# A change to a kernel

A Trainium2 kernel in raw Bass. Each change is traced through the code before it is run; then its result is given, and at the end why.

## The inputs

From the reference program:

~~~python
D_MODEL = 1024
BATCH = 1
SEQ = 256
DEPTH = 1
HEAD_DIM = 64
MIX_WIDTH = D_MODEL
A_WIDTH = MIX_WIDTH // 2
B_WIDTH = MIX_WIDTH - A_WIDTH
A_HEADS = A_WIDTH // HEAD_DIM
B_HEADS = B_WIDTH // (2 * HEAD_DIM)
DIL_PATTERNS = ((128, 1), (512, 4), (2048, 16))
BAND_BLOCK = 128
Q_BLOCK = 128
N_EXPERTS = 32
TOP_K = 4
D_FF = D_MODEL
SWIGLU_LIMIT = 7.0
SWIGLU_ALPHA = 1.702
MOE_BLOCK = 128
RMS_EPS = 1e-6
ATTN_SCALE = HEAD_DIM ** -0.5
IN_SIZES = (A_WIDTH, A_WIDTH, A_WIDTH, B_WIDTH, B_WIDTH, B_WIDTH)
IN_WIDTH = sum(IN_SIZES)
IN_SPLITS = tuple(int(v) for v in np.cumsum(IN_SIZES)[:-1])
DEPTH_2 = 2
GRID_W = 64
CTX_LEN = 256
N_Q_HEADS = 8
N_KV_HEADS = 2
GQA_GROUP = N_Q_HEADS // N_KV_HEADS
HEAD_DIM_2 = 128
ATTN_WIDTH = N_Q_HEADS * HEAD_DIM_2
KV_WIDTH = N_KV_HEADS * HEAD_DIM_2
ROPE_THETA = 10000.0
ROPE_FREQS = HEAD_DIM_2 // 4
ATTN_SCALE_2 = 1.0 / math.sqrt(HEAD_DIM_2)
GMLP_WIDTH = D_MODEL
GMLP_GROUPS = 4
GMLP_GROUP_DIM = GMLP_WIDTH // GMLP_GROUPS
def setup_inputs(seed=0):
    out = dict(first_inputs(seed))
    for name, value in second_inputs(seed + 1).items():
        if name != "x":
            out[name + "_2"] = value
    return out
def setup_inputs(seed=0):
    import zlib
    import numpy as np
    out = dict(_drawn_inputs(seed))
    spreads = {}
    factors = {'norm1_g': 2.817,
     'a_q_norm_g': 8.0,
     'a_k_norm_g': 8.0,
     'b_q_norm_g': 5.135,
     'b_k_norm_g': 4.755,
     'lambda_q1': 8.0,
     'lambda_q2': 2.914,
     'diff_norm_g': 4.555,
     'b_router': 4.59,
     'b_gate_up': 8.0,
     'b_down': 8.0,
     'ctx_2': 3.116,
     'q_norm_g_2': 8.0,
     'k_norm_g_2': 8.0,
     'conv_b_2': 7.909,
     'conv_norm_b_2': 8.0}
    for name, (base, spread) in spreads.items():
        noise = np.random.default_rng([zlib.crc32(name.encode()), seed]).standard_normal(out[name].shape)
        drawn = base * np.exp(spread * noise) if base else spread * noise
        out[name] = jnp.asarray(drawn.astype(out[name].dtype))
    for name, factor in factors.items():
        out[name] = (out[name] * factor).astype(out[name].dtype)
    return out
~~~

## The kernel

This version passes the check below. Parts that the changes do not touch are left out, as marked.

~~~python
from contextlib import ExitStack, contextmanager
import numpy as np
import concourse.bass as bass
from concourse import mybir
F32 = mybir.dt.float32
I32 = mybir.dt.int32
U32 = mybir.dt.uint32
ALU = mybir.AluOpType
ACT = mybir.ActivationFunctionType
AX = mybir.AxisListType.X
P = 128
D = 1024
KD = D // P
SEQ = 256
# ... lines 15 to 17 left out
NE, TOPK = 32, 4
# ... lines 19 to 25 left out
CPE = 12
# ... lines 27 to 32 left out
TAPS = 31
PADT = TAPS // 2
SEGW = SEQ + 2 * PADT
# ... lines 36 to 49 left out
HEAVY = ([("cg", k) for k in range(KD)] + [("qkv", i) for i in range(6)] + [("gu", i) for i in range(4)]
# ... lines 51 to 56 left out
def _place():
# ... lines 58 to 60 left out
    after = {("cg", 0): [("h", 3)], ("gu", 0): [("turn", 5)], ("qkv", 4): [("turn", 0)], ("qkv", 5): [("turn", 2)],
# ... lines 62 to 80 left out
        now = 10 * e + MOMENT[w]
        ready = lambda s: all(done.get(d, now) <= now - (14 if s == ("mu",) else 2) for d in after.get(s, []))
        if w in "AB":
            slots = 2 * (NBLK - START) - 1
            quota = -(-(2 * (e - START) + (w == "B")) * len(HEAVY) // (slots + 2))
            if heavy and ready(heavy[0]) and len(HEAVY) - len(heavy) < quota:
                place[e, w] = heavy.pop(0)
                done[place[e, w]] = now
        else:
            for s in light:
                if ready(s):
                    light.remove(s)
                    place[e, w] = s
                    done[s] = now
                    break
    assert not heavy and not light, (heavy, light)
    return place
# ... lines 98 to 103 stand in the diff
    def put(name, n, dram=None):
        nonlocal c, d
        CH[name] = c
        c += n
        if dram is None:
            DRAM[name] = d
            d += n
        else:
            DRAM[name] = dram
    put("w_in", 12)
    put("pair", 2 * PAIRG)
    put("w_out", 4)
    put("pair2", 2 * PAIRL)
    CH["moe"] = c
    DRAM["moe"] = d
    d += NE * CPE
    CX = d
    d += len(HEAVY)
    for e in range(NBLK):
        for ci in range(CPE):
# ... lines 124 to 130 stand in the diff
                put(("cx", PLACE[e, w]), 1, CX + HEAVY.index(PLACE[e, w]))
    CH["after_moe"] = c
    DRAM["after_moe"] = d
    for l in range(LAYERS):
        put(("cg", l), 8)
        put(("gu", l), 4)
        put(("gv", l), 4)
        for br in ("gmlp", "attn", "conv"):
            if br == "attn":
                put(("qkv", l), 6)
            for n in range(2):
                put(("gate", br, l, n), 2)
                put(("out", br, l, n), 2)
        put(("w_out", l), 4)
        for h in range(2):
            put(("ff1", l, h), 8)
            put(("ff2", l, h), 8)
    CH["total"] = c
    DRAM["total"] = d
_plan()
COL = {}
def _cols():
    c = 0
    def put(name, n):
        nonlocal c
        COL[name] = c
        c += n
    put("cond", 24)
    put("b_ada", 48)
    put("norm1", 8)
    put("norm2", 8)
    put("qk_a", 2)
    put("qk_b", 2)
    put("diff", 1)
    for l in range(LAYERS):
        for n, w in (("ada_b", 48), ("mix_pre", 8), ("mix_post", 8), ("gmlp_norm", 8), ("conv_b", 8),
                     ("conv_g", 8), ("conv_nb", 8), ("ffn_pre", 8), ("ffn_post", 8), ("conv_w", TAPS * 8)):
            put((n, l), w)
# ... lines 169 to 172 left out
def _cst():
    c = 0
    for name, n in (("ident", 128), ("ones", 128), ("tri", 128), ("iota", 2 * CAP), ("iotae", NE), ("index", 1), ("lane", 1), ("fold", 32), ("pairsel", 2), ("cos", 128),
# ... lines 176 to 182 left out
class Signals:
    def __init__(self, nc, ctx, known, per):
        self.nc, self.ctx, self.known, self.per = nc, ctx, known, per
        self.sems, self.count, self.marks, self.newper = {}, {}, {}, {}
        self.tag, self.i, self.prefix, self.asked = None, None, "", -1
    def sem(self, name):
        if name not in self.sems:
            self.sems[name] = self.ctx.enter_context(self.nc.semaphore(name))
        return self.sems[name]
    def mark(self, name, *keys, inc=1):
        name = self.prefix + name
        self.count[name] = self.count.get(name, 0) + inc
        for key in keys:
            assert (self.prefix, key) not in self.marks, key
            self.marks[self.prefix, key] = (name, self.count[name], self.tag)
        return self.sem(name), inc
    def at(self, key, lag=0):
        found = self.known.get((self.prefix, key)) or self.known.get(("", key))
        if found is None:
            assert not self.known, key
            return self.sem("unknown"), 1
        name, v, tag = found
        step, trips = self.per.get((tag, name), (0, 1))
        if tag is not None and tag == self.tag:
            v -= lag * step
            assert v >= 1, (key, v)
            return self.sem(name), self.i * step + v
        return self.sem(name), v + step * (trips - 1)
    def last(self, name):
        name = self.prefix + name
        if self.tag is None:
            return self.sem(name), self.count[name]
        return self.sem(name), self.i * self.per.get((self.tag, name), (1, 1))[0] + self.count[name]
    @contextmanager
    def loop(self, eng, tag, trips):
        start = dict(self.count)
        self.tag = self.prefix + tag
# ... lines 220 to 228 left out
def build(nc, args, known, per):
    stream, mods_d, mods2_d, cols_d, rows_d, cst_d, x_d, ctx_d, ws_d, wr_d, bd_d, bgu_d, out_d = args
    with ExitStack() as ctx:
        def sb(name, shape, dt=F32):
            return ctx.enter_context(nc.sbuf_tensor(name, shape, dt))
# ... lines 234 to 239 left out
        mod = sb("mod", [P, 48])
        modb = sb("modb", [P, 2, 48])
        aff = sb("aff", [P, 8, KD])
        cond = sb("cond", [P, 24])
        stats = sb("stats", [P, NSTAT])
        area = sb("area", [P, AREA])
        flag = sb("flag", [P, 2], I32)
        idx = sb("idx", [P, TT + 1, 8], U32)
        row_at = sb("row_at", [P, TT * TOPK], U32)
        slot_at = sb("slot_at", [P, 2], U32)
        ps = ctx.enter_context(nc.psum_tensor("ps", [P, 8, 512], F32))
        rows_h = nc.dram_tensor("input_rows", (2 * SEQ, 512), F32).ap()
        rows_y = nc.dram_tensor("expert_rows", (STORED * CAP, D), F32).ap()
        K = Signals(nc, ctx, known, per)
        mark, at, last = K.mark, K.at, K.last
        landed = [K.sem(f"weights_landed{s}") for s in range(RING)]
        inputs_stored = K.sem("input_rows_stored")
        inputs_came = [K.sem(f"input_rows_came{s}") for s in range(2)]
# ... lines 258 to 263 stand in the diff
        def v(off, *shape):
            n = int(np.prod(shape))
            assert off + n <= AREA, (off, n)
            ap = area[:, off:off + n]
            if len(shape) == 2:
                ap = ap.rearrange("p (a b) -> p a b", a=shape[0])
            if len(shape) == 3:
                ap = ap.rearrange("p (a b c) -> p a b c", a=shape[0], b=shape[1])
            return ap
        stat_at = {}
        stat_n = [0]
        def stat(key, n=1):
            if isinstance(key, tuple) and key[-1] in ("ms", "rt", "rstd"):
                key = key[:-1] + ("ssq",)
            if key not in stat_at:
                stat_at[key] = stat_n[0]
                stat_n[0] += n
                assert stat_n[0] <= NSTAT, stat_n
# ... lines 282 to 287 left out
        B1 = 2048
# ... lines 289 to 321 left out
        pick = v(B1 + 13269, TT, NE)
        gpick = v(B1 + 13333, TT, NE)
        eqb = v(B1 + 13397, TT, NE)
        gateT = v(B1 + 13461, SEQ)
        counts = v(B1 + 13717, NE)
        most = v(B1 + 13749, 8)
        came = [v(at_, D) for at_ in (25088, 26112, 18880, 19904)]
        gate2h = v(20928, 512)
        at_row = v(22704, TT, TOPK, NE)
        at_slot = v(22960, TT, TOPK)
        kept = v(22968, TT, TOPK)
        dgy = v(B1 + 2048, KD, P)
        gate2b = v(B1 + 3072, D)
        wr = v(23808, KD, NE)
        bdn = v(24064, D)
        mods = v(25088, 2, KD * MODW)
        def sums_at(e):
            return [m // MODG for m, at_ in enumerate(MOD_AT) if at_ is not None and at_ in ((e - 1, 1), (e, 0)) and m % MODG == MODG - 1]
# ... lines 340 to 350 stand in the diff
        def landing(m):
            n = m - LATE if m < HALF else m - HALF
            return (middle_landed if m < HALF else later_landed)[m % 2], 16 * (1 + n // 2)
        part2l = con("distB", 2 * MODC * P).rearrange("p (s n) -> p s n", s=2)
        part2lt = con("distB", MODC * P, 2 * MODC * P)
        hTc = v(B1 + 2048, KD, SEQ)
        gvc = v(B1 + 13760, TT, D)
        mergedc = v(B1 + 13760, KD, SEQ)
        glpc = v(18880, KD, SEGW)
        prc = v(21680, 512)
        ptc = v(22192, TT, SEQ)
        rsc = v(21680, SEQ)
        uTc = v(27136, KD, SEQ)
        tqc = v(27136, 4, 512)
        yc = v(27136, TT, D)
        qTc = v(29184, KD, SEQ)
        xnc = v(29184, TT, D)
        dgc = v(29184, KD, P)
# ... lines 369 to 372 left out
        def cvp(m):
            return v(21168 if m == 0 else 18880 + 2 * SEGW * (m - 1), 2, SEQ)
# ... lines 375 to 381 left out
        glp = v(10240, KD, 2, SEGW)
# ... lines 383 to 398 left out
        spill_landed = [K.sem(f"spill_weights_landed{s}") for s in range(RING)]
# ... lines 400 to 410 left out
        def _(pe):
# ... lines 412 to 429 left out
            def chunk(c):
                if c > K.asked:
                    pe.wait_ge(landed[c % RING], 16 * (c // RING + 1))
                    K.asked = c
                return ring[:, c % RING]
            def closed(ins, key, c, last_of_chunk, last_of_group):
                if last_of_chunk:
                    ins.then_inc(*mark("weights_used", ("chunk", c), *([("full", key)] if last_of_group else [])))
                elif last_of_group:
                    ins.then_inc(*mark("product_full", ("full", key)))
            def features(first, kgs, rhs, n, key, j0=0, nb=4, ready=None):
                for j in range(nb):
                    b = claim("acc", (key, j0 + j))
                    for k in range(4 * kgs):
                        if ready and j == 0:
                            pe.wait_ge(*at(ready[k]))
                        w = chunk(first + k // 4)
# ... lines 447 to 449 left out
            def tokens(first, kgs, lhs, tiles, key, ready=None, then=None):
                for t in range(tiles):
                    b = claim("acc", (key, t))
                    for k in range(4 * kgs):
                        if ready and t == 0:
                            pe.wait_ge(*at(ready[k]))
                        w = chunk(first + k // 4)
# ... lines 457 to 460 left out
            def close_sums(key, chunks, b):
                for m, g in enumerate(chunks):
# ... lines 463 to 482 left out
            for g in range(3):
                tokens(CH["w_in"] + 2 * g, 2, lambda k, t: hT1[:, k, t * P:(t + 1) * P], TT, ("proj", g),
# ... lines 485 to 487 left out
            def later_products():
                for g in range(3, 6):
                    for t in range(TT):
                        key = (("proj", g), t)
                        b = claim("side", key)
                        for k in range(KD):
                            c = CH["w_in"] + 2 * g + k // 4
                            w = chunk(c)
# ... lines 496 to 499 left out
            def pair_products():
                for n in range(PAIRG + PAIRL):
                    b = claim("side", ("pair", n))
                    pe.wait_ge(*at("condb"))
                    for k in range(KD):
                        c = (CH["pair"] + 2 * n if n < PAIRG else CH["pair2"] + 2 * (n - PAIRG)) + k // 4
                        w = chunk(c)
# ... lines 507 to 516 left out
            def fold_pair(n):
# ... lines 518 to 523 left out
                for j in range(4):
                    i = mm(ps[:, b, c0 + 2 * j:c0 + 2 * j + 2], pairb[n][:, j * P:(j + 1) * P], con("pairsel", 2), start=True, stop=True)
# ... lines 526 to 572 left out
            for k in range(KD):
                turn(lambda t: o1[:, t, k * P:(k + 1) * P], ("oT", k), TT, ["oA" if k < 4 else "oB"])
            for g in range(2):
                features(CH["w_out"] + 2 * g, 2, lambda k: hT1[:, k, :], SEQ, "mix", 4 * g,
                         ready=None if g else [("drained", ("oT", k)) for k in range(KD)])
# ... lines 578 to 626 left out
            def context_heavy(step, second):
# ... lines 628 to 630 left out
                if step == ("cg", 0):
# ... lines 632 to 636 left out
                n = CH["cx", step]
                w = chunk(n).rearrange("p a (b n) -> p (a b) n", n=SEQ)
# ... lines 639 to 648 left out
                ins.then_inc(*mark("weights_used", ("chunk", n), ("full", key)))
# ... lines 650 to 693 left out
                    pe.wait_ge(*at(("C", "cv") if kind == "mu" else ("C", "cvsq")))
                    for k in range(KD):
                        ins = mm(ps[:, b, 0:SEQ], ones, cvc(k) if kind == "mu" else uTc[:, k, :], start=(k == 0), stop=(k == KD - 1))
                    ins.then_inc(*mark("mixed_full", ("full", key)))
                if kind == "bc":
                    pe.wait_ge(*at(("C", "dg")))
                    for j in range(4):
                        ins = mm(quarter(j), ones, dgc[:, 4 * i + j], start=True, stop=True)
                    ins.then_inc(*mark("spread_full", ("full", key)))
            def context_at(e):
                def work(place):
                    step = PLACE.get((e, place))
                    if place == "A" and e < TT:
                        totals_begin(e)
                    if step and place in "AB":
                        context_heavy(step, place == "B" and e < STORED)
                    elif step:
# ... lines 711 to 716 stand in the diff
                    base = 16 * (2 * NE * (K.spill_pass) + ci // RING + 1)
                    pe.wait_ge(spill_landed[ci % RING], K.i * 32 + base)
                return ring[:, ci % RING]
            def half(h):
                return slice(CAP * h, CAP * h + CAP)
            def project(tag, e, name, bank, first):
                for k in range(KD):
                    w = expert_chunk(e, first + k // 2, k % 2 == 0)
                    for h in range(2):
                        i = mm(ps[half(h), bank, :], xT[:, k % 4, half(k // 4)], w[:, 2 * (k % 2) + h, :],
                               start=False, stop=(k == KD - 1))
                    if k % 2:
                        i.then_inc(*mark("weights_used", (tag, "chunk", first + k // 2), *([(tag, name)] if k == KD - 1 else [])))
            def biases(tag, before):
                pe.wait_ge(*before("row"))
                for n in range(4):
                    r = slice(NE * n, NE * n + NE)
# ... lines 734 to 761 left out
            def expert(tag, e, before, scattered, weighed, upcoming, sums, work):
# ... lines 763 to 805 left out
                    if upcoming:
                        pe.wait_ge(*at((tag, "xT")))
                    for g in sums_at(e):
                        pe.wait_ge(*at(("folded", g)))
                        for r in range(4):
                            i = mm(ps[32 * r:32 * r + 32, TURN, 0:2 * MODG * MODC], con("fold", 32),
                                   folded[:, g % 2, r].rearrange("p f s -> p (f s)"), start=True, stop=True)
                    i.then_inc(*mark("modulation_full", (tag, "sums")))
                pe.wait_ge(*at((tag, "act")))
                for c in range(4):
                    i = nc.tensor.transpose(ps[:, GATE, c * P:(c + 1) * P], actb[:, c * P:(c + 1) * P], ident)
                i.then_inc(*mark("hidden_turned", (tag, "aTr")))
                work("B")
                work("l2")
                pe.wait_ge(*at((tag, "actT")))
                for k in range(KD):
                    w = expert_chunk(e, 8 + k // 2, k % 2 == 0)
                    for h in range(2):
# ... lines 824 to 830 stand in the diff
                    pe.wait_ge(*at((done, "y")))
                    pe.wait_ge(*at((done, "y+", 1) if t == 0 else (("end", tag), "y+", 0)))
                    scatter(("end", tag), t)
            def idle(place):
                pass
            pe.wait_ge(*at("bgu"))
            first = ("first", "moe")
            pe.wait_ge(*at((first, "sel")))
            gather(first)
            for n in range(PAIRG + 2, PAIRG + PAIRL):
                fold_pair(n)
            turn_rows(first)
            pe.wait_ge(*at(("drained", ("pairs", PAIRG))))
            for e in range(NBLK):
                prev = ("moe", e - 1) if e else first
                expert(("moe", e), e, lambda key: at((prev, key)), e > STORED, e >= STORED, e < NE, True, context_at(e))
            ending("moe", ("moe", NE))
            for e in range(NBLK, NBLK + 8):
# ... lines 849 to 852 left out
            with nc.tensor.If(over > 0):
                K.prefix = "spill_"
                for p in range(1, NPASS):
                    tag = f"moe{p}"
                    K.spill_pass = p - 1
                    pe.wait_ge(*at((("end", f"moe{p - 1}" if p > 1 else "moe"), "y+", 1)))
# ... lines 859 to 862 left out
                    with K.loop(pe, tag, NE):
                        expert(tag, None, lambda key: at((tag, key), lag=1), True, True, True, False, idle)
                    ending(tag, tag)
                pe.wait_ge(*at((("end", f"moe{NPASS - 1}"), "y+", 1)))
                K.prefix = ""
            for b in (0, 1, 2, 3, 6, 7):
                users.pop(b, None)
            for l in range(LAYERS):
# ... lines 871 to 882 left out
                for g in range(4):
                    features(CH["cg", l] + 2 * g, 2, hx, N, (L, "cg"), 4 * g,
# ... lines 885 to 887 left out
                for g in range(2):
                    features(CH["gu", l] + 2 * g, 2, hx, N, (L, "gu"), 4 * g)
                for g in range(2):
                    tokens(CH["gv", l] + 2 * g, 2, lambda k, t: hT[:, k, t * P:(t + 1) * P], nt, (L, "gv", g))
# ... lines 892 to 900 left out
                def branch(br, src, ready, between=None, after_gate=None):
                    for g in range(2):
                        if g and between:
                            between()
                        features(CH["gate", br, l, g], 2, hx, N, (L, "gate", br), 4 * g)
                        if g == 0 and after_gate:
                            after_gate()
                        features(CH["out", br, l, g], 2, lambda k: src[:, k, 0:N], N, (L, "out", br), 4 * g,
                                 ready=None if g else ready)
                branch("gmlp", uT, [(L, "usv", f) for f in range(KD)], after_gate=spatial)
                for g in range(3):
                    tokens(CH["qkv", l] + 2 * g, 2, lambda k, t: hT[:, k, t * P:(t + 1) * P],
# ... lines 913 to 929 left out
                def turn_probs(h, seg):
                    nk = 4 if seg == 0 else 2
                    key = (L, h, seg)
                    par = units.index((h, seg)) % 2
                    for t in range(TT):
                        turn(lambda j: tmp[:, 2 * par + t, j * P:(j + 1) * P], (key, "pt", t), nk, [(key, "p", t)])
                def average(h, seg):
# ... lines 937 to 939 left out
                    par = units.index((h, seg)) % 2
# ... lines 941 to 986 left out
                def parts(c, key, halves, between):
                    bs = [claim("acc", (key, j)) for j in range(4)]
                    for n, (lo, hi) in enumerate(halves):
                        between(n)
                        for j in range(4):
                            for k in range(KD):
                                if j == 0:
                                    pe.wait_ge(*at(("drained", ((L, "h2", n), k))))
                                w = chunk(c + k // 4)
# ... lines 996 to 999 left out
                def mixed(t, g):
                    b = claim("acc", ((L, "wo", g), t))
                    for k in range(KD):
                        if t == 0 and g == 0:
                            pe.wait_ge(*at((L, "merged", k)))
                        c = CH["w_out", l] + 2 * g + k // 4
                        i = mm(ps[:, b, :], merged[:, k, t * P:(t + 1) * P], chunk(c)[:, k % 4, :], start=(k == 0), stop=(k == KD - 1))
# ... lines 1007 to 1012 left out
                if l == 0:
                    parts(CH["ff1", l, 0], (L, "ff1", 0), ((SEQ, 2 * SEQ), (0, SEQ)),
                          lambda n: turned_rows((L, "h2", 1), (L, "xn2"), 0, TT) if n else None)
                    later_sums(MODS // MODG - 1, 1)
                else:
                    parts(CH["ff1", l, 0], (L, "ff1", 0), ((0, P), (P, SEQ)),
                          lambda n: turned_rows((L, "h2", n), (L, "xn2"), n, n + 1))
                for hf in range(2):
                    for g in range(4):
                        if g or hf:
                            features(CH["ff1", l, hf] + 2 * g, 2, hf_, nf * P, (L, "ff1", hf), 4 * g)
# ... lines 1024 to 1027 left out
                    for g in range(2):
# ... lines 1029 to 1033 left out
                        tokens(CH["ff2", l, hf] + 4 * g, 4, lambda k, t: hid[:, k, t * P:(t + 1) * P], nf, (L, "ff2", hf, g),
# ... lines 1035 to 1037 left out
        def _(dve):
# ... lines 1039 to 1132 left out
                V.tensor_copy(condb[:, :, 32 * s:32 * s + 32], cond[:, 8 + 8 * s:16 + 8 * s].unsqueeze(2).to_broadcast([P, KD, 32])).then_inc(*mark("vector_steps", *(["condb"] if s else [])))
# ... lines 1134 to 1190 left out
                V.tensor_copy(ov, ps[:, B(key), 0:256].rearrange("p (t d) -> p t d", t=TT)).then_inc(*mark("vector_steps", ("drained", key)))
# ... lines 1192 to 1233 left out
            for k in range(KD):
                dve.wait_ge(*at(("full", ("oT", k))))
                g = col("diff") if k >= 4 else 1.0
                TS(hT1[:, k, :], ps[:, B(("oT", k)), 0:SEQ], g, None, ALU.mult).then_inc(*mark("turned_read", ("drained", ("oT", k))))
# ... lines 1238 to 1259 left out
                V.tensor_copy(idxf[:, t, :], idx[:, t, :]).then_inc(*mark("vector_steps"))
# ... lines 1261 to 1290 left out
                V.tensor_copy(gate[:, 0:NE, t], gpick[:, t, :]).then_inc(*mark("vector_steps"))
# ... lines 1292 to 1297 left out
            def busiest():
# ... lines 1299 to 1302 left out
                V.tensor_copy(flag[:, 1:2], idx[:, TT, 0:1]).then_inc(*mark("vector_steps"))
                V.tensor_copy(stat("top"), idx[:, TT, 0:1]).then_inc(*mark("vector_steps"))
# ... lines 1305 to 1308 left out
                TS(onehot[:, NE:NBLK], con("index", 1), stat("top"), None, ALU.is_equal).then_inc(*mark("vector_steps"))
                TS(eqb[:, 0, :], con("iotae", NE), stat("top"), None, ALU.is_equal).then_inc(*mark("vector_steps"))
# ... lines 1311 to 1316 left out
                    V.tensor_reduce(table[:, NE, :], pick, AX, ALU.add).then_inc(*mark("vector_steps"))
# ... lines 1318 to 1341 left out
            def modulation_parts(at_):
                if at_ in MOD_AT:
                    m = MOD_AT.index(at_)
# ... lines 1345 to 1377 left out
            def context_taps():
                w = lambda k, tap: col(("conv_w", 0), tap * 8 + k)
                for m in range(KD // 2):
                    for tap in range(TAPS):
                        for k in (2 * m, 2 * m + 1):
                            src = glpc[:, k, tap:tap + SEQ]
# ... lines 1384 to 1393 left out
            after_cg = [at_ for at_, step in PLACE.items() if step == ("cg", KD - 1)][0][0]
            def context_fill(e, n):
                if e > after_cg:
                    for _ in range(n):
                        if next(ctaps, 0) == 0:
                            return
            def pairs(a):
                return a.rearrange("p (a q) -> p a q", a=2)
            def context_heavy(step):
                kind, i = step[0], step[-1]
                key = ("C",) + step
                if kind in ("gate", "wo") or step == ("qkv", 1):
                    if step == ("wo", 3):
                        r = rstd_of(("C", "y"), TT, D)
                        dve.wait_ge(*at(("drained", ("C", "bc", 1))))
                        for t in range(TT):
                            STT(yc[:, t, :], yc[:, t, :], r[:, t:t + 1], bcc, ALU.mult, ALU.mult).then_inc(*mark("vector_steps"))
                            dve.wait_ge(*last("vector_steps"))
                            TT_(ctxr[:, t, :], ctxr[:, t, :], yc[:, t, :], ALU.add).then_inc(*mark("x_updated", ("L0", "x1", TT + t)))
                    return
                dve.wait_ge(*at(("full", key)))
                b = B(key)
                if kind == "cg":
                    dve.wait_ge(*at(("C", "sig", i)))
                    TT_(glpc[:, i, PADT:PADT + SEQ], ps[:, b, 0:SEQ], tbc[:, 0:SEQ], ALU.mult).then_inc(*mark("products_taken", ("drained", key)))
                    if i == KD - 1:
                        dve.wait_ge(*last("products_taken"))
                if kind in ("gu", "gv"):
                    if step == ("gu", 0):
                        dve.wait_ge(*at(("full", ("C", "turn", 5))))
                    dve.wait_ge(*at(("sq", key)))
                    TS(tbc, tbc, 0.044715, 1.0, ALU.mult, ALU.add).then_inc(*mark("vector_steps"))
                    dve.wait_ge(*last("vector_steps"))
                    TT_(tbc, tbc, ps[:, b, :], ALU.mult).then_inc(*mark("cubics_ready", ("cub", key)))
                    dve.wait_ge(*at(("gs", key)))
                    dst = uTc[:, 2 * i:2 * i + 2, :] if kind == "gu" else gvc[:, :, SEQ * i:SEQ * i + SEQ]
                    TT_(dst, pairs(tbc), pairs(ps[:, b, :]), ALU.mult).then_inc(*mark("products_taken", ("drained", key)))
                    if step == ("gv", 3):
                        dve.wait_ge(*at(("C", "gvq")))
                        V.tensor_reduce(stat((("C", "gv"), "ssq"), TT), stat(("C", "gvq"), 8).rearrange("p (t i) -> p t i", t=TT), AX, ALU.add).then_inc(*mark("vector_steps", ("ssq", ("C", "gv"))))
                        r = rstd_of(("C", "gv"), TT, D)
                        for t in range(TT):
# ... lines 1436 to 1457 left out
                        TT_(dst, dst, pairs(tbc), ALU.add).then_inc(*mark("products_taken", ("drained", key), *([("C", "merged")] if step == ("out", "conv", 3) else [])))
                    dve.wait_ge(*last("products_taken"))
                    if step == ("out", "attn", 3):
                        TT_(modb[:, 1, 16:24], mod2[:, 0, 1, 16:24], col(("ada_b", 0), 16, 8), ALU.add).then_inc(*mark("vector_steps"))
                        dve.wait_ge(*last("vector_steps"))
                        TT_(aff[:, 5], modb[:, 1, 16:24], col(("mix_post", 0), 0, 8), ALU.mult).then_inc(*mark("vector_steps"))
                        dve.wait_ge(*last("vector_steps"))
                        for k in range(KD):
                            j = TS(dgc[:, k], ident, aff[:, 5, k:k + 1], None, ALU.mult)
                        j.then_inc(*mark("diagonals", ("C", "dg")))
            def context_light(step):
                kind, i = step[0], step[-1]
                key = ("C",) + step
                if kind in ("turn", "prob", "avg", "bc"):
                    return
                if step == ("h", 0):
                    dve.wait_ge(*last("modulation_read"))
                    TT_(modb[:, 1, 0:16], mod2[:, 0, 1, 0:16], col(("ada_b", 0), 0, 16), ALU.add).then_inc(*mark("vector_steps"))
                    dve.wait_ge(*last("vector_steps"))
                    STT(aff[:, 1], modb[:, 1, 8:16], 1.0, col(("mix_pre", 0), 0, 8), ALU.add, ALU.mult).then_inc(*mark("vector_steps"))
                    V.memset(glpc[:, :, 0:PADT], 0.0).then_inc(*mark("vector_steps"))
                    V.memset(glpc[:, :, SEQ + PADT:SEGW], 0.0).then_inc(*mark("vector_steps"))
                    dve.wait_ge(*last("vector_steps"))
                if kind == "mu":
                    context_fill(NBLK, 1000)
                dve.wait_ge(*at(("full", key)))
                b = B(key)
                if kind == "h":
                    for j in range(2):
                        k = 2 * i + j
                        n = TS(hTc[:, k, :], ps[:, b, j * SEQ:(j + 1) * SEQ], aff[:, 1, k:k + 1], modb[:, 1, k:k + 1], ALU.mult, ALU.add)
                    n.then_inc(*mark("modulated", ("drained", key)))
                if kind == "score":
                    V.tensor_reduce(stat(("C", "nm"), TT), pairs(ps[:, b, :]), AX, ALU.max, negate=True).then_inc(*mark("maxima_ready", ("C", "nm", i)))
                    dve.wait_ge(*at(("drained", key)))
                    V.reciprocal(stat(("C", "rd"), TT), stat(("C", "den"), TT)).then_inc(*mark("vector_steps"))
                    dve.wait_ge(*last("vector_steps"))
                    TT_(pairs(prc), pairs(prc), stat(("C", "rd"), TT).unsqueeze(2).to_broadcast([P, TT, SEQ]), ALU.mult).then_inc(*mark("probs_ready", ("C", "p", i)))
                if kind == "sv":
                    for j in range(2):
                        f = 2 * i + j
                        bs = rows[:, ROW["bs"] + P * i:ROW["bs"] + P * i + P].unsqueeze(1).to_broadcast([P, TT, P])
# ... lines 1500 to 1539 left out
                V.tensor_reduce(at_slot, at_row, AX, ALU.add).then_inc(*mark("vector_steps"))
# ... lines 1541 to 1563 left out
            def expert(tag, e, before, scattered, weighed, upcoming, main, work):
# ... lines 1565 to 1620 left out
                if not upcoming:
# ... lines 1622 to 1625 left out
                    dve.wait_ge(*at((tag, "chunk", CPE - 1)))
# ... lines 1627 to 1641 left out
            first = ("first", "moe")
            choose(first, 0)
            V.tensor_reduce(onehot[:, 0:NE], ident.rearrange("p (r e) -> p e r", e=NE), AX, ALU.add).then_inc(*mark("vector_steps"))
# ... lines 1645 to 1651 left out
            for e in range(NBLK):
                prev = ("moe", e - 1) if e else first
                expert(("moe", e), e, lambda key: at((prev, key)), e > STORED, e >= STORED, e < NE, True, context_at(e))
            for t in range(TT):
                tag = ("end", "moe")
# ... lines 1657 to 1663 left out
            with nc.vector.If(over > 0):
                K.prefix = "spill_"
                V.memset(yacc, 0.0).then_inc(*mark("vector_steps"))
                dve.wait_ge(*last("vector_steps"))
                for p in range(1, NPASS):
                    tag = f"moe{p}"
# ... lines 1670 to 1674 left out
                    dve.wait_ge(*at((("moe", NBLK - 1), "bias")) if p == 1 else last("row_picked"))
                    V.tensor_copy(pickrow, onehot[:, 0:1].to_broadcast([P, CAP])).then_inc(*mark("row_picked", (("first", tag), "row")))
                    dve.wait_ge(*at((("first", tag), "rows")))
                    with K.loop(dve, tag, NE) as e:
# ... lines 1679 to 1684 left out
                K.prefix = ""
# ... lines 1686 to 1712 left out
            for l in range(LAYERS):
# ... lines 1714 to 1724 left out
                V.memset(glp[:, :, :, 0:PADT], 0.0).then_inc(*mark("vector_steps"))
                dve.wait_ge(*last("vector_steps"))
                V.memset(glp[:, :, :, SEQ + PADT:SEGW], 0.0).then_inc(*mark("vector_steps"))
# ... lines 1728 to 1739 left out
                for k in range(KD):
                    ka, kb = ((L, "cg"), 2 * k), ((L, "cg"), 2 * k + 1)
                    dve.wait_ge(*at(("full", ka)))
                    dve.wait_ge(*at(("drained", kb)))
                    TT_(glp[:, k, 0:ns, PADT:PADT + SEQ], segs(ps[:, B(ka), 0:N]), segs(tmp[:, k % 4, 0:N]), ALU.mult).then_inc(*mark("products_taken", ("drained", ka)))
# ... lines 1745 to 2000 left out
        def _(act):
# ... lines 2002 to 2008 left out
            def sumsq(key, tiles, junk, ready=()):
                for r in ready:
                    act.wait_ge(*at(r))
                for t, src in enumerate(tiles):
# ... lines 2013 to 2059 left out
            for h in range(B_HEADS):
# ... lines 2061 to 2073 left out
                A(pairb[h], ps[:, B(("pair", h)), :], ACT.Identity).then_inc(*mark("products_copied", ("drained", ("pair", h))))
# ... lines 2075 to 2079 left out
            def pair_sums(n):
                act.wait_ge(*at(("full", ("pair", n))))
                act.wait_ge(*at(("full", ("pairs", n - 2)) if n > PAIRG + 1 else ("part", MOD1 - 1)))
                A(pairb[n], ps[:, B(("pair", n)), :], ACT.Identity).then_inc(*mark("products_copied", ("drained", ("pair", n))))
# ... lines 2084 to 2108 left out
            def context_heavy(step):
# ... lines 2110 to 2115 left out
                earlier = [p for p in HEAVY[:HEAVY.index(step)] if p[0] not in ("gate", "wo") and p != ("qkv", 1)]
                if earlier and kind != "wo" and step != ("qkv", 1):
                    act.wait_ge(*at(("drained", ("C",) + earlier[-1])))
                if kind == "cg":
# ... lines 2120 to 2200 left out
            def expert(tag, weighed, upcoming, store, work):
# ... lines 2202 to 2222 left out
                act.wait_ge(*at((tag, "chunk", CPE - 1)))
# ... lines 2224 to 2232 left out
            rows_in(("first", "moe"))
            context_squares()
            for e in range(NBLK):
                expert(("moe", e), e >= STORED, e < NE, (e,), context_at(e))
            act.wait_ge(*at("flag"))
            over = nc.scalar.value_load(flag[0:1, 0:1], min_val=0, max_val=1)
            with nc.scalar.If(over > 0):
                K.prefix = "spill_"
                for p in range(1, NPASS):
                    tag = f"moe{p}"
                    A(stat(("primer", tag)), stat(("x1", "rt"), TT)[:, 0:1], ACT.Identity).then_inc(*mark("outputs_ready"))
                    rows_in(("first", tag))
                    with K.loop(act, tag, NE):
                        expert(tag, True, True, None, idle)
                K.prefix = ""
            for l in range(LAYERS):
# ... lines 2249 to 2262 left out
                for k in range(KD):
                    kb = ((L, "cg"), 2 * k + 1)
                    act.wait_ge(*at(("full", kb)))
                    if k >= 4:
                        act.wait_ge(*at(("drained", ((L, "cg"), 2 * k - 8))))
# ... lines 2268 to 2275 left out
                for n in range(len(items) + 1):
                    if n < len(items):
                        key, dst, w_ = items[n]
                        act.wait_ge(*at(("full", key)))
                        act.wait_ge(*at(("drained", items[n - 4][0]) if n >= 4 else ("drained", ((L, "cg"), 8 + 2 * n))))
# ... lines 2281 to 2371 left out
                        if j >= 8:
                            act.wait_ge(*at((L, "hid", hf, j - 8)))
                        elif hf:
                            act.wait_ge(*at((L, "hid", 0, j + 8)))
                        A(tmp[:, j % 8, 0:NF], ps[:, B(key), 0:NF], ACT.Relu).then_inc(*mark("relus_ready", ("drained", key)))
                    if hf == 0:
                        spread(1)
                        for g in range(2):
                            for t in range(nf):
                                key = ((L, "ff2", 0, g), t)
                                act.wait_ge(*at(("full", key)))
                                A(yb[:, t, 512 * g:512 * g + 512], ps[:, B(key), :], ACT.Identity).then_inc(*mark("products_copied", ("drained", key)))
                for t in range(nf):
                    sumsq(((L, "y", 1), t), [yb[:, t, :]], junkb, [("drained", ((L, "ff2", 1, 1), t))])
                    if l + 1 < LAYERS:
                        sumsq(((f"L{l + 1}", "n1"), t), rowsx[t:t + 1], junkb, [(L, "x2", t)])
        @block.gpsimd
# ... lines 2389 to 2394 stand in the diff
                if n < NBLK:
                    pool.wait_ge(*at(("found", n)))
                    pool.wait_ge(*at((("moe", n - 3) if n > 2 else ("first", "moe"), "xTr")))
                    nc.gpsimd.indirect_dma_start(xes[n % 2], None, rows_h, bass.IndirectOffsetOnAxis(ap=slot_at[:, n % 2:n % 2 + 1], axis=0)).then_inc(inputs_came[n % 2], 16)
            pool.wait_ge(*at("row_at"))
            pool.wait_ge(rows_stored, 32 * STORED)
            for n in range(TT * TOPK):
                if n >= 4:
                    pool.wait_ge(*at(("taken", n - 4)))
                t, j = n % TT, n // TT
                nc.gpsimd.indirect_dma_start(came[n % 4], None, rows_y, bass.IndirectOffsetOnAxis(ap=row_at[:, TOPK * t + j:TOPK * t + j + 1], axis=0)).then_inc(rows_came[n % 4], 16)
            pool.wait_ge(*at(("L0", "xn", 0)))
            for l in range(LAYERS):
                N = SEQ
                L = f"L{l}"
                def load_sums(m):
                    if m > LATE + 1:
                        pool.wait_ge(*at(("part2", m - 2)))
# ... lines 2413 to 2415 left out
                for br in ("attn", "conv"):
                    for f in range(KD):
# ... lines 2418 to 2421 left out
                        if l == 0 and (br, f) in (("attn", 0), ("conv", 3), ("conv", 4)):
                            load_sums(HALF + 1 + (("attn", 0), ("conv", 3), ("conv", 4)).index((br, f)))
        @block.sync
        def _(sp):
            used = K.sem("weights_used")
            def load(c, slot_, sem):
                sp.dma_start(ring[:, slot_], stream[c].rearrange("p (k n) -> p k n", k=4)).then_inc(sem, 16)
            def one(c, d):
                if c >= RING:
                    sp.wait_ge(used, c - RING + 1)
                load(d, c % RING, landed[c % RING])
# ... lines 2433 to 2436 left out
            end, cut = CH["total"], CH["after_moe"]
            for g in range(EARLY):
                load_mod(g)
            for c in range(CH["moe"]):
                one(c, c)
                for g in {6: (6, 7), 7: (8,), 8: (9, 10), 9: (11,), 10: (12,), 11: (13,), 12: (14,), 13: (15,)}.get(c, ()):
                    load_mod(g)
            sp.wait_ge(*at(("part", MOD1 - 1)))
            def context(e, place):
                step = PLACE.get((e, place))
                if step and place in "AB":
                    one(CH["cx", step], DRAM["cx", step])
            for e in range(NBLK):
                if e == NE:
                    sp.wait_ge(*at("flag"))
                    top = nc.sync.value_load(flag[0:1, 1:2], min_val=0, max_val=NE - 1)
                for ci in range(CPE):
# ... lines 2454 to 2460 stand in the diff
            over = nc.sync.value_load(flag[0:1, 0:1], min_val=0, max_val=1)
            with nc.sync.If(over > 0):
                sp.wait_ge(used, CH["after_moe"])
                again = K.sem("spill_weights_used")
                for ci in range(CPE):
                    if ci >= RING:
                        sp.wait_ge(again, ci - RING + 1)
                    load(DRAM["moe"] + ci, ci % RING, spill_landed[ci % RING])
                for p in range(NPASS - 1):
                    with sp.Fori(0 if p else 1, NE) as e:
                        for ci in range(CPE):
                            sp.wait_ge(again, e * CPE + (CPE * NE * p + ci - RING + 1))
                            load(e * CPE + (DRAM["moe"] + ci), ci % RING, spill_landed[ci % RING])
                sp.wait_ge(again, CPE * NE * (NPASS - 1))
            shift = DRAM["after_moe"] - cut
            nxt_c = cut
            while nxt_c % RING:
                one(nxt_c, nxt_c + shift)
# ... lines 2479 to 2484 left out
            for c in range(full_ * RING, end):
                one(c, c + shift)
# ... lines 2487 to 2491 left out
            sp.wait_ge(K.sem("stored"), 16 * TT)
    return K
def _constants():
# ... lines 2495 to 2501 left out
    c[:, CST["index"]] = p % NE
# ... lines 2503 to 2517 left out
        at = P * t
# ... lines 2519 to 2525 left out
def kernel(**inputs):
# ... lines 2527 to 2529 left out
    stream = np.empty((DRAM["total"], P, 2048), np.float32)
    def put(name, w):
        c = _chunks(w)
        at = DRAM[name]
        stream[at:at + len(c)] = c
# ... lines 2535 to 2538 left out
    put("w_in", a["w_in"][0])
    put("pair", a["ada_w_2"][0][:, 0:512 * PAIRG])
    put("w_out", a["w_out"][0])
    put("pair2", a["ada_w_2"][0][:, 512 * PAIRG:512 * (PAIRG + PAIRL)])
    for e in range(NE):
        at = DRAM["moe"] + CPE * e
        gu = a["w_gate_up"][0, e]
        for n, w in enumerate((gu[:, 0:D], gu[:, D:2 * D], a["w_down"][0, e])):
            stream[at + 4 * n:at + 4 * n + 4] = w.reshape(4, 2, P, D).transpose(0, 2, 1, 3).reshape(4, P, 2048)
    for l in range(LAYERS):
        w = a["w_in_2"][l]
        cg = w[:, 3584:5632].reshape(D, 2, KD, P).transpose(0, 2, 1, 3).reshape(D, 2 * D)
        put(("cg", l), cg)
        put(("gu", l), w[:, 1536:2560])
        put(("gv", l), w[:, 2560:3584])
        put(("qkv", l), w[:, 0:1536])
        for br, off, out in (("attn", 0, "w_attn_o_2"), ("gmlp", 1024, "w_gmlp_o_2"), ("conv", 2048, "w_conv_o_2")):
            for n in range(2):
                put(("gate", br, l, n), w[:, 5632 + off + 512 * n:5632 + off + 512 * n + 512])
                put(("out", br, l, n), a[out][l][:, 512 * n:512 * n + 512])
        put(("w_out", l), a["w_out_2"][l])
        for h in range(2):
            put(("ff1", l, h), a["w_ff1_2"][l][:, 2048 * h:2048 * h + 2048])
            put(("ff2", l, h), a["w_ff2_2"][l][2048 * h:2048 * h + 2048])
    w = a["w_in_2"][0]
    out_of = {"attn": (0, a["w_attn_o_2"][0]), "gmlp": (1024, a["w_gmlp_o_2"][0]), "conv": (2048, a["w_conv_o_2"][0])}
    for step in HEAVY:
        kind, i = step[0], step[-1]
        if kind == "cg":
# ... lines 2568 to 2576 left out
        stream[DRAM["cx", step]] = part.reshape(KD, P, SEQ).transpose(1, 0, 2).reshape(P, 2048)
# ... lines 2578 to 2598 left out
    arrays = {
        "stream": stream,
# ... lines 2601 to 2612 left out
    def program(known, per):
        nc = bacc.Bacc("TRN2", target_bir_lowering=False, num_devices=1)
        args = [nc.dram_tensor(n, w.shape, F32, kind="ExternalInput").ap() for n, w in arrays.items()]
        args.append(nc.dram_tensor("out", (P, TT, D), F32, kind="ExternalOutput").ap())
# ... lines 2617 to 2621 left out
~~~

## The check

Each version is built for the chip and then run in the instruction-level simulator with its race detector on. The run must end, and the outputs must be finite and agree with the reference within bounds. A version can fail by a data race, a semaphore race, a deadlock, NaN or inf, wrong values, a read of memory that it has not written, or a refusal by the build. The simulator fills memory that was never written with NaN and refuses most reads of bytes that still belong to an earlier tile.

## Change 1, to the kernel above

~~~diff
--- before.py
+++ after.py
@@ -98,6 +98,7 @@
 PLACE = _place()
 CH = {}
 DRAM = {}
+SPARE = [(0, ci) for ci in range(8, 12)]
 def _plan():
     c = 0
     d = 0
@@ -124,7 +125,8 @@
             for w in "AB" if ci == 8 else "":
                 if (e, w) in PLACE:
                     put(("cx", PLACE[e, w]), 1, CX + HEAVY.index(PLACE[e, w]))
-            put(("moe", e, ci), 1, DRAM["moe"] + (e * CPE if e < NE else 0) + ci)
+            if (e, ci) not in SPARE:
+                put(("moe", e, ci), 1, DRAM["moe"] + (e * CPE if e < NE else 0) + ci)
     for e in range(NBLK, NBLK + 8):
         for w in "AB":
             if (e, w) in PLACE:
@@ -258,6 +260,7 @@
         rows_stored = K.sem("expert_rows_stored")
         rows_came = [K.sem(f"expert_rows_came{s}") for s in range(4)]
         shared_landed = K.sem("shared_modulation_landed")
+        spare_landed = K.sem("spare_weights_landed")
         later_landed = [K.sem(f"later_modulation_landed{s}") for s in range(2)]
         middle_landed = [K.sem(f"middle_modulation_landed{s}") for s in range(2)]
         mods_landed = [K.sem(f"modulation_weights_landed{s}") for s in range(2)]
@@ -340,11 +343,12 @@
         def part1(g):
             return v(B1 + 14336 if g == EARLY - 1 else MODW * (g % EARLY if g < EARLY else g - EARLY), MODW)
         condb = v(B1 + 4096, KD, 64)
-        pairb = [v(B1 + 4608, 512), v(B1 + 7168, 512)] * 2 + [v(27136, 512), v(27648, 512)] * 2
+        pairb = [v(B1 + 4608, 512), v(B1 + 7168, 512)] * 2 + [v(29184, 512), v(29696, 512)] * 2
         part2 = v(B1 + 15808, MODC, MODC * P)
         part2t = v(B1 + 16320, 2 * MODC * P)
         folded = rows[:, 0:256].rearrange("p (g r f s) -> p g r f s", g=2, r=4, f=MODG * MODC)
         mods2 = v(25088, KD, MODC * P)
+        spare = [v(at_, 4, 512) for at_ in (25088, 27136, 15808, 18880)]
         modsl = [v(8192, KD, MODC * P), v(23008, KD, MODC * P)]
         modsm = [modsl[0], v(20960, KD, MODC * P)]
         HALF = LATE + MODG // 2
@@ -711,6 +715,10 @@
                         context_light(step)
                 return work
             def expert_chunk(e, ci, wait_it):
+                if not K.prefix and (e, ci) in SPARE:
+                    n = SPARE.index((e, ci))
+                    pe.wait_ge(spare_landed, 16 * (n + 1))
+                    return spare[n]
                 if not K.prefix:
                     return chunk(CH["moe", e, ci])
                 if wait_it:
@@ -824,7 +832,7 @@
                         i = mm(ps[half(h), APART if apart else DOWN, :], actT[:, k % 4, half(k // 4)], w[:, 2 * (k % 2) + h, :],
                                start=(k == 0), stop=(k == KD - 1))
                     if k % 2:
-                        i.then_inc(*mark("weights_used", (tag, "chunk", 8 + k // 2)))
+                        i.then_inc(*mark("spare_used" if (e, 8 + k // 2) in SPARE else "weights_used", (tag, "chunk", 8 + k // 2)))
                 work("l3")
             def ending(tag, done):
                 for t in range(TT):
@@ -2389,6 +2397,10 @@
         def _(pool):
             pool.wait_ge(*at("x1"))
             pool.wait_ge(*at(("part", MOD1 - 1)))
+            for n, (e, ci) in enumerate(SPARE):
+                if n == 2:
+                    pool.wait_ge(*at(("full", ("oT", KD - 1))))
+                pool.dma_start(spare[n], stream[DRAM["moe"] + CPE * e + ci].rearrange("p (k n) -> p k n", k=4)).then_inc(spare_landed, 16)
             pool.wait_ge(inputs_stored, 64)
             for e in range(NBLK):
                 n = e + 2
@@ -2454,7 +2466,8 @@
                     if ci == 8:
                         context(e, "A")
                         context(e, "B")
-                    one(CH["moe", e, ci], DRAM["moe", e, ci] if e < NE else top * CPE + (DRAM["moe"] + ci))
+                    if (e, ci) not in SPARE:
+                        one(CH["moe", e, ci], DRAM["moe", e, ci] if e < NE else top * CPE + (DRAM["moe"] + ci))
             for e in range(NBLK, NBLK + 8):
                 for place in "AB":
                     context(e, place)
~~~

### Trace

1. The diff, hunk by hunk.
   - `SPARE` names the four down-projection chunks (0,8)..(0,11).
   - `_plan` gives those chunks no ring number.
   - A new semaphore `spare_weights_landed` is bound as `spare_landed`.
   - `pairb[4..7]` moves from 27136/27648 to 29184/29696.
   - `spare` holds four views of 2048 words at 25088, 27136, 15808 and 18880.
   - `expert_chunk` waits on `spare_landed` and returns `spare[n]`.
   - The down projection marks `spare_used` for those chunks.
   - The gpsimd queue gets four DMAs, with one extra wait before the third.
   - The sync queue skips the same four loads.

2. Ring numbering. Could skipping four numbers break slots or `used`? `put(("moe", e, ci), 1, ...)` is skipped for (0,8..11), so the counter `c` stays dense. Expert 0 keeps ci 0..7, then any `cx` entries planned at ci 8, then (1,0). The sync side skips the same four, and `one` waits `used >= c - RING + 1`. On PE each remaining chunk marks `weights_used` once and the spare ones mark `spare_used`, so the count stays c+1 after chunk c. `CH["after_moe"]` also falls by four, so `sp.wait_ge(used, CH["after_moe"])` still matches. `shift = DRAM["after_moe"] - cut` is computed, so the tail shifts with it.

3. DRAM addresses. The skipped `put` passed a `dram` value, and on that branch `d` is not advanced. `d += NE * CPE` stands before the loop, so the stream layout is unchanged. The pool reads `stream[DRAM["moe"] + CPE * e + ci]`, rows moe+8..moe+11, which the host fills as `w_down` of expert 0 (n = 2, `at + 8`). The view `"p (k n) -> p k n", k=4` gives [128, 4, 512], the same as `load`, and `w[:, 2 * (k % 2) + h, :]` indexes it the same way.

4. Marks. `(tag, "chunk", 8 + k // 2)` is now under `spare_used` for e = 0: values 1..4. ACT waits with `at((tag, "chunk", CPE - 1))`, which looks up name and value together, giving `spare_used >= 4`. In the spill loop `e` is None, so `(None, ...) in SPARE` is false and the step per trip is unchanged. This closes.

5. Sizes. Each `spare` view is 4*512 = 2048 words: 25088..27136, 27136..29184, 15808..17856, 18880..20928. They are disjoint. `part2` starts at B1+15808 = 17856, just after the third. `most` ends at B1+13757 = 15805, below 15808. `pairb` now covers 29184..30208, clear of `spare[1]`. `qTc`, `xnc` and `dgc` also start at 29184; the users of `qTc` and `dgc` are context steps, and `_place` orders those, with part of the ordering left out.

6. Earlier users of the bytes. `mods` starts at 25088 and is the early modulation staging. The pool waits `at(("part", MOD1 - 1))` before its first DMA. That closes `mods` if PE or DVE consumption of the last part is what that mark denotes; the marking line is left out. Views at 15808 and 18880 are guarded by the new wait `("full", ("oT", KD - 1))`, meaning the last transpose of `o1` is done on PE. What else lived there in the attention stage is left out. `gvc` (15808) and `glpc` (18880, memset at step ("h", 0)) come later, and their guards or placement are partly left out, so nothing is concluded about them.

7. Engine legality. A plain float32 DRAM to SBUF copy from the gpsimd queue is a normal SWDGE DMA; there is no cast and 128 partitions are written. No PSUM is touched.

8. The semaphore of the four DMAs. The increments are `.then_inc(spare_landed, 16)` for n = 0, 1, 2, 3, all on the same semaphore. The waits on PE are `pe.wait_ge(spare_landed, 16 * (n + 1))`: 16, 32, 48, 64. Does anything make DMA n complete before DMA n+1 is issued?
   - Between n = 0 and n = 1 the pool executes no wait. Both are in flight together, 1 MiB each.
   - Before n = 2 the pool waits for `("full", ("oT", 7))`, a PE event that does not depend on `spare_landed`. DMA 0 and 1 may still be running.
   - Between n = 2 and n = 3 there is no wait.

9. Does queue order supply the missing order? The Trainium skill's DMA page says it does not. Sixteen SDMA engines each post +1 when their own share lands, and they finish independently. It names exactly this form: with two DMAs in flight on one semaphore, a wait for 16*(k+1) can pass before DMA k has landed, because DMA k+1's early engines fill the count. A trace with real values: DMA 0 has 12 of 16 shares down and DMA 1 has 4 engines ahead. The semaphore reads 16, PE passes the n = 0 wait, and four engines' shares of `spare[0]` are not guaranteed. Only the last wait, 64, is met by one set of increments.

10. Does another PE wait cover it? Before these matmuls PE waits `(tag, "act")` and `(tag, "actT")`, products of expert 0. The pool issues `indirect_dma_start(xes[n % 2], ...)` after the spare DMAs, but PE waits on no `inputs_came` before these matmuls. Nothing printed on the pool waits `spare_landed` either. The suspicion stands.

11. Comparison with the surrounding code. Ring loads use `landed[c % RING]`, one semaphore per slot with reuse behind `used`. Row gathers use `rows_came[n % 4]` and `inputs_came[n % 2]`, one per in-flight buffer. `inputs_stored` is waited by the pool at 64, and `rows_stored` at `32 * STORED`. The new semaphore is the printed one that takes intermediate values while several DMAs are open.

12. Deadlock. The pool's third DMA waits for a PE transpose that comes before the expert stage, and PE waits for the spares only inside expert 0. No cycle appears among the printed lines.

13. Weighing. The numbering, marks, addresses and shapes hold. The overlaps with `mods`, `glpc` and attention buffers rest on lines left out and are only possible faults. The shared semaphore is visible in full: the waits 16, 32 and 48 can be met by increments of different unordered DMAs. This is independent of the data, and the race detector can meet it at PE's first wait on `spare_landed` in expert 0. The forecast is a semaphore race.

Verdict before the run: it fails with a semaphore race (chance of passing: 12 in 100).

### Result

The version failed with a data race.

~~~text
RaceCondition: Single-core race (core 0)
WRITE(area) without proper synchronization with prior op WRITE(area) that updates spare_weights_landed to 64, but this WRITE only waited on spare_weights_landed >= 0. The prior op is SDMA packets on SWDGE queue 0 (qPoolDynamic) engines 0,1,2,3,4,5,6,7,8,9,10,11,12,13,14,15 (#3 on engine 0).
Prior Instruction I-18012 :  PL DMACopy out=[dt.float32@area_set+18880:[[31456, 128], [1, 2048]]] in=[dt.float32@stream_set+11272192:[[2048, 128], [1, 2048]]] queue=qPoolDynamic mode=Copy oob_is_err=True cce_op=AluOpType.bypass single_packet=False ant_dge_precooked=False  update:S[spare_weights_landed]+=16
Current Instruction I-10231 : DVE Memset out=[dt.float32@area_set+18880:[[31456, 128], [286, 8], [1, 15]]] mode=Const constant=0  update:S[vector_steps]++1
~~~

## Trying a fix

The prior op is the fourth spare DMA: its queue update brings `spare_weights_landed` to 64, and it writes 2048 words at 18880. The current op is DVE's first `V.memset(glpc[:, :, 0:PADT], 0.0)`: 8 rows of 15, stepped by 286, also from 18880. DVE has waited for no landing (>= 0). The waits printed at step ("h", 0) name neither the load nor PE's last use of `spare[3]`. The view at 18880 set this off. A DVE wait for that use could deadlock if ("h", 0) stands before expert 0's down projection, as is likely. No other range is provably free in the printed lines, so chunk (0, 11) returns to the ring. PE's partial waits on one semaphore, which step 9 doubted, must count all the loads.

~~~diff
--- before.py
+++ after.py
@@ -99,5 +99,5 @@
 CH = {}
 DRAM = {}
-SPARE = [(0, ci) for ci in range(8, 12)]
+SPARE = [(0, ci) for ci in range(8, 11)]
 def _plan():
     c = 0
@@ -349,5 +349,5 @@
         folded = rows[:, 0:256].rearrange("p (g r f s) -> p g r f s", g=2, r=4, f=MODG * MODC)
         mods2 = v(25088, KD, MODC * P)
-        spare = [v(at_, 4, 512) for at_ in (25088, 27136, 15808, 18880)]
+        spare = [v(at_, 4, 512) for at_ in (25088, 27136, 15808)]
         modsl = [v(8192, KD, MODC * P), v(23008, KD, MODC * P)]
         modsm = [modsl[0], v(20960, KD, MODC * P)]
@@ -718,5 +718,5 @@
                 if not K.prefix and (e, ci) in SPARE:
                     n = SPARE.index((e, ci))
-                    pe.wait_ge(spare_landed, 16 * (n + 1))
+                    pe.wait_ge(spare_landed, 16 * len(SPARE))
                     return spare[n]
                 if not K.prefix:
~~~

No spare load touches 18880 any more, and three of the four chunks still bypass the ring. PE waits for 48, the sum of all three loads, so no increment is left uncounted. Chunk 11 regains its number, load and `weights_used` mark together, so the counts agree. The risk is a hidden second fault: `mods2` shares 25088, context views share 27136, and `xnc` shares 29184 with the moved `pairb`; their guards are partly left out. Chance of passing: 50 in 100.

The patched version passed the check.

The pass confirms that with no load at 18880 the memset race is gone. That cures it; nothing was run on a chip. The three hunks were never run apart, so the wait for 48 is unproven by itself. Chunk (0, 11) loses its prefetch, and the use of `spare[0]` now waits for all three loads. Placing ("h", 0) before expert 0's down projection was a guess at left-out lines. Pad memsets at ("cg", 0) would have to come after PE's last use of `spare[3]`.

## Why change 1 failed

The deciding rule, from the Trainium skill's overview of the architecture, is that engines run in parallel and only semaphores order them. Before the change no spare load wrote these words, so the memset needed no wait for one. On a chip a load that lands after the memset would put weights into the zeroed pads of the convolution input, and a memset between the landing and PE's use would damage expert 0's down weights.

The shared count is a second fault, which this run did not report. An increment that a wait does not count is safe when ordered after the wait or after the increments that it counted, and these loads had neither order.

The trace in hindsight. Step 6 named the very pair, 18880 and "`glpc` (18880, memset at step ("h", 0))", then concluded nothing because guards were "partly left out". The branch is printed: `dve.wait_ge(*last("modulation_read"))` and one wait on `last("vector_steps")` are the only waits it executes before the first memset, and the wait for `("full", key)` comes after both. Neither names the load or PE's use of it. Earlier waits on DVE's queue are partly left out, so those lines alone made the race a strong suspicion; the message's `>= 0` settles it. Calling the memset "later" assumed an order without a line. Step 5 checked the views against `part2`, `most` and `pairb`, but did not compute `glpc`'s extent, 18880..21168. Step 13 therefore filed this overlap under unseen lines.

Steps 8 and 9 are sound about the second fault: the waits for 16, 32 and 48 can be met by mixed increments. Forecasting that fault as the one reported was the miss.

To carry over. When a prefetch is placed in words that another view also covers, compute both extents and find what orders each later writer after the prefetch's last reader: a wait or an explicit drain on the writer's queue that reaches that reader directly or through other engines. Early memsets of pads count as writers, even when the data they frame comes much later.
